# A change to a kernel

A Trainium2 kernel in Tile for eight cores. Each change is traced through the code before it is run; then its result is given, and at the end why.

## The inputs

From the reference program:

~~~python
D_MODEL = 1024
BATCH = 1
SEQ = 2048
DEPTH = 1
GRID_W = 64
CTX_LEN = 256
N_FOURIER_GROUPS = 4
FOURIER_GROUP_DIM = 128
FOURIER_WIDTH = N_FOURIER_GROUPS * FOURIER_GROUP_DIM
NA_HEADS = 8
HEAD_DIM = 64
NA_WIDTH = NA_HEADS * HEAD_DIM
IN_WIDTH = FOURIER_WIDTH + 3 * NA_WIDTH
WIN_ROWS = 8
WIN_COLS = 16
N_BRANCHES = 2
D_FF = 4 * D_MODEL
ROPE_THETA = 10000.0
NORM_EPS = 1e-6
N_MOD = 6
kernel_name = "hybrid_fourier_natten_dit_block"
_drawn_inputs = setup_float32
def setup_float32(seed: int = 0) -> dict:
    key = jax.random.key(0)
    ks = jax.random.split(key, 20)
    nrm = lambda k, shape, s: jax.random.normal(k, shape, jnp.float32) * s
    return {
        "x": nrm(ks[0], (BATCH, SEQ, D_MODEL), 1.0),
        "c": nrm(ks[1], (BATCH, D_MODEL), 1.0),
        "ctx": nrm(ks[2], (BATCH, CTX_LEN, D_MODEL), 1.0),
        "c_ctx": nrm(ks[3], (D_MODEL,), 1.0),
        "w_ada": nrm(ks[4], (DEPTH, D_MODEL, N_MOD * D_MODEL), D_MODEL ** -0.5),
        "b_ada": nrm(ks[5], (DEPTH, N_MOD * D_MODEL), 0.02),
        "norm1_g": 1.0 + nrm(ks[6], (DEPTH, D_MODEL), 0.02),
        "norm2_g": 1.0 + nrm(ks[7], (DEPTH, D_MODEL), 0.02),
        "w_in": nrm(ks[8], (DEPTH, D_MODEL, IN_WIDTH), D_MODEL ** -0.5),
        "q_norm_g": 1.0 + nrm(ks[9], (DEPTH, HEAD_DIM), 0.02),
        "k_norm_g": 1.0 + nrm(ks[10], (DEPTH, HEAD_DIM), 0.02),
        "rpb": nrm(ks[11], (DEPTH, NA_HEADS, 2 * WIN_ROWS - 1, 2 * WIN_COLS - 1), 0.1),
        "w_branch_gate": nrm(ks[12], (DEPTH, D_MODEL, N_BRANCHES * D_MODEL), D_MODEL ** -0.5),
        "w_fourier_out": nrm(ks[13], (DEPTH, FOURIER_WIDTH, D_MODEL), FOURIER_WIDTH ** -0.5),
        "w_attn_out": nrm(ks[14], (DEPTH, NA_WIDTH, D_MODEL), NA_WIDTH ** -0.5),
        "w_out": nrm(ks[15], (DEPTH, D_MODEL, D_MODEL), D_MODEL ** -0.5),
        "w_mlp1": nrm(ks[16], (DEPTH, D_MODEL, D_FF), D_MODEL ** -0.5),
        "w_mlp2": nrm(ks[17], (DEPTH, D_FF, D_MODEL), D_FF ** -0.5),
    }
def setup_float32(seed=0):
    import zlib
    import numpy as np
    out = dict(_drawn_inputs(seed))
    spreads = {}
    factors = {'norm1_g': 8.0, 'norm2_g': 3.38, 'q_norm_g': 8.0, 'k_norm_g': 8.0, 'rpb': 8.0}
    for name, (base, spread) in spreads.items():
        noise = np.random.default_rng([zlib.crc32(name.encode()), seed]).standard_normal(out[name].shape)
        drawn = base * np.exp(spread * noise) if base else spread * noise
        out[name] = __import__('jax').numpy.asarray(drawn.astype(out[name].dtype))
    for name, factor in factors.items():
        out[name] = (out[name] * factor).astype(out[name].dtype)
    return out
def setup_inputs():
    return {k: jnp.asarray(v).astype(jnp.bfloat16) for k, v in setup_float32(0).items()}
~~~

## The kernel

This version passes the check below.

~~~python
import numpy as np
import concourse.bass as bass
from concourse import mybir
BF = mybir.dt.bfloat16
F16 = mybir.dt.float16
F32 = mybir.dt.float32
ALU = mybir.AluOpType
AF = mybir.ActivationFunctionType
KB = 1024
GROUPS = [list(range(8))]
ENGINES = {getattr(mybir.EngineType, e) for e in ("PE", "SP", "Pool", "DVE", "Activation")}
def input_shard_spec():
    eight = ("core_a", "core_b", "hbm")
    return {
        "ctx": (None, eight, None),
        "rpb": (None, eight, None, None),
    }
def _tables():
    p = np.arange(128)
    ident = np.eye(128, dtype=np.float16)
    block = (p[:, None] // 16 == p[None, :] // 16).astype(np.float16)
    d = np.arange(128)[:, None]
    rt = np.concatenate(
        [np.cos(2 * np.pi * d * np.arange(65)[None] / 128), np.sin(2 * np.pi * d * np.arange(1, 64)[None] / 128)], 1
    ) / 16.0
    ones = np.ones((128, 128), np.float16)
    q, key = p, np.arange(64)
    c = q % 64
    a = q // 64
    cs = np.clip(c - 8, 0, 48)
    col_ok = (key[None] >= cs[:, None]) & (key[None] < cs[:, None] + 16)
    colmask = np.where(col_ok, 0.0, -30000.0)
    rho = np.arange(9)
    row_ok = (rho[None] >= a[:, None]) & (rho[None] < a[:, None] + 8)
    inner = np.where(row_ok[:, :, None] & col_ok[:, None, :], 0.0, -30000.0).reshape(128, 576)
    consts = np.concatenate([ident, block, rt, ones], 1).astype(np.float16)
    masks = np.concatenate([colmask, inner], 1).astype(np.float16)
    loc = 2 * p[:, None] + np.arange(2)[None]
    n = (loc // 128 * 1024 + loc % 128)[:, None, :] + 128 * np.arange(8)[None, :, None]
    k = 128 * np.arange(8)[:, None] + np.arange(128)[None]
    ang = 2 * np.pi * ((n[None, :, :, :, None] * k[:, None, None, None, :]) % 2048) / 2048
    cs_t = (np.stack([np.cos(ang), np.sin(ang)], 4) / 32.0).reshape(8, 128, 4096).astype(np.float16)
    i = p % 16
    freq = 10000.0 ** (-(2.0 * i) / 32.0)
    rope = np.zeros((8, 128, 2, 68), np.float16)
    for r in range(8):
        ang = freq[:, None] * np.concatenate([2 * r + np.array([0, 1, 16, 17]), np.arange(64)])[None]
        rope[r, :, 0], rope[r, :, 1] = np.cos(ang), np.sin(ang)
    flip = np.zeros((128, 128), np.float16)
    flip[p, a * 64 + 63 - c] = 1.0
    return consts, masks, cs_t, rope, flip
def kernel(tc, ins, outs):
    nc = tc.nc
    consts_np, masks_np, cs_np, rope_np, flip_np = _tables()
    t_consts = nc.inline_tensor(consts_np, name="t_consts")
    t_masks = nc.inline_tensor(masks_np, name="t_masks")
    t_cs = nc.inline_tensor(cs_np, name="t_cs")
    t_rope = nc.inline_tensor(rope_np, name="t_rope")
    t_flip = nc.inline_tensor(flip_np, name="t_flip")
    w_in = ins["w_in"][0].rearrange("(k p) n -> p k n", p=128)
    w_gate = ins["w_branch_gate"][0].rearrange("(k p) n -> p k n", p=128)
    w_fo = ins["w_fourier_out"][0].rearrange("(k p) n -> p k n", p=128)
    w_ao = ins["w_attn_out"][0].rearrange("(k p) n -> p k n", p=128)
    w_out = ins["w_out"][0].rearrange("(k p) n -> p k n", p=128)
    w_1 = ins["w_mlp1"][0].rearrange("(k p) n -> p k n", p=128)
    w_2 = ins["w_mlp2"][0].rearrange("(k p) n -> p k n", p=128)
    w_ada = ins["w_ada"][0].rearrange("(p k) n -> p k n", k=8)
    b_ada = ins["b_ada"]
    out = outs[0][0].rearrange("(t r p) n -> p r t n", r=8, t=2)
    with (
        tc.sbuf_pool(name="sb", bufs=1) as pool,
        tc.psum_pool(name="ps", bufs=1) as pp,
        tc.tile_pool(name="dr", bufs=1, space=bass.MemoryType.DRAM) as dpool,
        tc.manual_schedule(engines=ENGINES),
    ):
        cnt = [0]
        def S(name, shape, dt, off):
            cnt[0] += 1
            return pool.tile(shape, dt, name=f"{name}_{cnt[0]}", offset=int(off * KB))
        def mm(shape, dt=F32):
            return pp.tile(shape, dt, name="mm", tag="mm", bufs=3)
        def big(shape, dt=F32):
            return pp.tile(shape, dt, name="big", tag="big", bufs=2)
        def aux(shape, dt=F32):
            return pp.tile(shape, dt, name="aux", tag="aux", bufs=1)
        def after(inst, other, why):
            tc.add_manual_dep(
                inst.ins, other.ins.name,
                mybir.DependencyInfo(mybir.DependencyClass.Sync, mybir.DependencyReason.DATA), reason=why,
            )
        chain = []
        def load(dst, src, behind=None):
            d = nc.sync.dma_start(out=dst, in_=src)
            if behind is not None:
                after(d, behind, "the exchange goes first")
            elif len(chain) >= 2:
                after(d, chain[-2], "short DMA queue")
            chain.append(d)
            return d
        xt = S("xt", [128, 2, 1024], BF, 160)
        hxT = S("hxT", [128, 8, 288], F16, 164)
        qT = S("qT", [128, 8, 256], F16, 168.5)
        kT = S("kT", [128, 8, 288], F16, 172.5)
        vT = S("vT", [64, 8, 288], F16, 177)
        th = S("th", [128, 16, 256], F16, 181.5)
        cst = S("cst", [128, 512], F16, 189.5)
        ident, block, rtab, ones = (cst[:, 128 * i : 128 * i + 128] for i in range(4))
        msk = S("msk", [128, 640], F16, 190.5)
        colmask, inner = msk[:, 0:64], msk[:, 64:640]
        yrecv = S("yrecv", [128, 2, 8, 64], F16, 59)
        pall = S("pall", [128, 8, 2, 512], F16, 112)
        sm = 62.0
        ad1 = S("ad1", [128, 4], F32, sm)
        ad1all = S("ad1all", [128, 8, 2, 2], F32, sm + 0.125)
        ad2 = S("ad2", [128, 4], F32, sm + 0.25)
        ad2all = S("ad2all", [128, 4, 8], F32, sm + 0.375)
        sT = S("sT", [128, 8, 2], F16, sm + 0.5)
        gn = S("gn", [128, 64], F32, sm + 0.8125)
        gqk = S("gqk", [128, 16], F32, sm + 0.625)
        modA = S("modA", [128, 16], F32, sm + 0.6875)
        st = S("st", [128, 16], F32, sm + 0.75)
        cT = S("cT", [128, 2, 8], BF, sm + 1.125)
        cE = S("cE", [128, 2, 8], F32, sm + 1.1875)
        epsb = S("epsb", [128, 2], F32, sm + 1.25)
        nmx = S("nmx", [128, 16], F32, sm + 1.3125)
        rsum = S("rsum", [128, 32], F32, sm + 1.375)
        gn_r = S("gn_r", [64, 128], BF, sm + 1.5)
        gq_r = S("gq_r", [8, 16], BF, sm + 1.75)
        nc.scalar.dma_start(out=cT[:, 0], in_=ins["c"][0].rearrange("(p k) -> p k", k=8))
        nc.scalar.dma_start(out=cT[:, 1], in_=ins["c_ctx"].rearrange("(p k) -> p k", k=8))
        nc.scalar.preload_act_table_set("natural_log_exp_and_others")
        pid = nc.sync.partition_id()
        wad1 = S("wad1", [128, 8, 256], BF, 64)
        nc.sync.dma_start(out=xt[:, 0], in_=ins["x"][0][bass.ds(pid * 128, 128)])
        nc.sync.dma_start(out=wad1[:], in_=w_ada[:, :, bass.ds(pid * 256, 256)])
        nc.sync.dma_start(out=xt[:, 1], in_=ins["x"][0][bass.ds(pid * 128 + 1024, 128)])
        ct = S("ct", [32, 1024], BF, 128)
        rp = S("rp", [15, 128], BF, 56)
        rps = S("rps", [15, 31], BF, 56.25)
        nc.scalar.dma_start(out=ct[:], in_=ins["ctx"][0])
        nc.scalar.dma_start(out=cst[:], in_=t_consts[:, :])
        nc.gpsimd.dma_start(out=gq_r[0:4], in_=ins["q_norm_g"][0].rearrange("(j i) -> j i", j=4))
        nc.gpsimd.dma_start(out=gq_r[4:8], in_=ins["k_norm_g"][0].rearrange("(j i) -> j i", j=4))
        nc.gpsimd.dma_start(out=gn_r[0:8], in_=ins["norm1_g"][0].rearrange("(r c) -> r c", r=8))
        nc.gpsimd.dma_start(out=gn_r[8:16], in_=ins["norm2_g"][0].rearrange("(r c) -> r c", r=8))
        nc.gpsimd.dma_start(out=gn_r[16:64], in_=b_ada[0].rearrange("(r c) -> r c", r=48))
        nc.gpsimd.memset(qT[64:128], 0.0)
        nc.gpsimd.memset(kT[64:128], 0.0)
        win = {}
        for idx, g in enumerate((2, 1, 3, 0)):
            win[g] = S("win", [128, 8, 512], BF, 8 * idx)
        chain.append(nc.sync.dma_start(out=win[2][:, 4:8], in_=w_in[:, 4:8, 1024:1536]))
        rope = S("rope", [128, 2, 68], F16, 157)
        nc.sync.dma_start(out=rope[:], in_=t_rope[bass.ds(pid, 1)][0])
        nc.sync.dma_start(out=rps[:], in_=ins["rpb"][0, 0])
        zero = S("zero", [128, 512], F16, 133)
        nc.vector.memset(zero[:], 0.0)
        pk = [big([128, 2, 512]) for _ in range(2)]
        def warm(n, first=False):
            for i in range(n):
                for j in range(4):
                    if first and i == 0 or n > 1 or j == i % 4:
                        nc.tensor.matmul(
                            pk[j // 2][:, j % 2], lhsT=zero[:, 0:128], rhs=zero[:], start=first and i == 0, stop=False
                        )
        warm(2, first=True)
        nc.vector.memset(epsb[:, 0:1], 1e-6)
        nc.vector.memset(epsb[:, 1:2], 64e-6)
        with tc.collective(
            replica_groups=GROUPS,
            shared_outs=[ad1all[:], ad2all[:], kT[0:64], vT[:], qT[0:64], pall[:], yrecv[:]],
            sems=7,
        ) as cc:
            s_ad1, s_ad2, s_k, s_q, s_v, s_p, s_y = cc.sems
            nc.scalar.activation(out=cE[:], in_=cT[:], func=AF.Exp, scale=-1.0)
            nc.vector.tensor_scalar(out=cE[:], in0=cE[:], scalar1=1.0, scalar2=None, op0=ALU.add)
            nc.vector.reciprocal(out=cE[:], in_=cE[:])
            nc.vector.tensor_tensor(
                out=sT[:].rearrange("p k c -> p c k"), in0=cE[:], in1=cT[:], op=ALU.mult
            )
            pa = aux([128, 4])
            for m in range(2):
                o = pa[:, 2 * m : 2 * m + 2]
                for k in range(8):
                    nc.tensor.matmul(
                        o, lhsT=wad1[:, k, 128 * m : 128 * m + 128], rhs=sT[:, k], start=k == 0, stop=k == 7
                    )
            nc.vector.tensor_copy(ad1[:], pa[:])
            n = cc.remote_dma_broadcast_einops(
                ad1all[:].rearrange("p r m c -> p r (m c)"), ad1[:], remote_sem=s_ad1, repeat="R p f -> S p R f"
            )
            first = cc.last_trigger
            cc.wait_inc(s_ad1, n, acquire=[ad1all[:]])
            load(win[2][:, 0:4], w_in[:, 0:4, 1024:1536], behind=first)
            load(win[1][:], w_in[:, :, 512:1024])
            load(win[3][:], w_in[:, :, 1536:2048])
            rpd = dpool.tile([15, 128], BF, name="rpd")
            nc.gpsimd.memset(rp[:], 0.0)
            nc.gpsimd.tensor_copy(rp[:, 48:79], rps[:])
            nc.sync.dma_start(out=rpd[:], in_=rp[:])
            load(win[0][:], w_in[:, :, 0:512])
            flip = S("flip", [128, 128], F16, 56.5)
            nc.sync.dma_start(out=flip[:], in_=t_flip[:, :])
            nc.sync.dma_start(out=msk[:], in_=t_masks[:, :])
            tbf = S("tbf", [128, 14, 64], BF, 57)
            for a in range(2):
                src = bass.AP(rpd[:].tensor, rpd[:].offset + (1 - a) * 128, [[1, 64], [128, 14], [1, 64]])
                nc.sync.dma_start(out=tbf[64 * a : 64 * a + 64], in_=src)
            wg = [S("wg", [128, 8, 512], BF, off) for off in (64, 72, 80, 88)]
            load(wg[0][:], w_gate[:, :, 0:512])
            grep = S("grep", [8, 8, 16], BF, 61)
            nc.vector.tensor_copy(grep[:], gq_r[:].unsqueeze(1).to_broadcast([8, 8, 16]))
            pg = aux([128, 72])
            nc.tensor.matmul(pg[:, 0:64], lhsT=gn_r[:], rhs=ident[0:64, 0:64], start=True, stop=True)
            nc.tensor.matmul(
                pg[:, 64:72], lhsT=grep[:].rearrange("p a b -> p (a b)"), rhs=ident[0:8, 0:8], start=True, stop=True
            )
            sq = S("sq", [128, 1024], F16, 130)
            sqx = S("sqx", [128, 1024], F16, 136)
            xh = S("xh", [128, 2, 1024], F16, 132)
            ch = S("ch", [32, 1024], F16, 138)
            nc.scalar.activation(out=sq[:], in_=xt[:, 0], func=AF.Square, accum_out=st[:, 0:1])
            nc.vector.tensor_tensor_reduce(
                out=sqx[:], in0=xt[:, 1], in1=xt[:, 1], scale=1.0, scalar=0.0, op0=ALU.mult, op1=ALU.add,
                accum_out=st[:, 1:2],
            )
            nc.scalar.activation(out=sq[0:32], in_=ct[:], func=AF.Square, accum_out=st[0:32, 2:3])
            nc.vector.tensor_copy(gn[:], pg[:, 0:64])
            for a, b, pn in ((0, 2, 128), (2, 3, 32)):
                nc.scalar.activation(
                    out=st[0:pn, a:b], in_=st[0:pn, a:b], func=AF.Ln, scale=1.0 / 1024, bias=epsb[0:pn, 0:1]
                )
                nc.scalar.activation(out=st[0:pn, a:b], in_=st[0:pn, a:b], func=AF.Exp, scale=-0.5)
            for t in range(2):
                nc.vector.tensor_scalar(
                    out=xh[:, t], in0=xt[:, t], scalar1=st[:, t : t + 1], scalar2=None, op0=ALU.mult
                )
            nc.vector.tensor_scalar(out=ch[:], in0=ct[:], scalar1=st[0:32, 2:3], scalar2=None, op0=ALU.mult)
            px = [mm([128, 4, 256], F16) for _ in range(2)]
            pc = mm([128, 8, 32], F16)
            for t in range(2):
                for k in range(8):
                    nc.tensor.transpose(
                        px[k // 4][:, k % 4, 128 * t : 128 * t + 128], xh[:, t, 128 * k : 128 * k + 128], ident
                    )
            for k in range(8):
                nc.tensor.transpose(pc[:, k], ch[:, 128 * k : 128 * k + 128], ident[0:32, 0:32])
            wperm, tabs = {}, {}
            def permute(g, ks):
                for k in ks:
                    nc.vector.tensor_copy(
                        wperm[g][:, k].rearrange("p j h i -> p h j i"),
                        win[g][:, k].rearrange("p (h j i) -> p h j i", h=8, j=4),
                    )
            for g, off in ((2, 32), (1, 40)):
                wperm[g] = S("wperm", [128, 8, 4, 8, 16], BF, off)
            permute(2, range(4, 8))
            shf = ad1all[:, 0:4].rearrange("p r m c -> p (r m) c")
            scl = ad1all[:, 4:8].rearrange("p r m c -> p (r m) c")
            adl = ad1all[:].rearrange("p r m c -> p (r m) c")
            nc.vector.tensor_tensor(
                out=adl, in0=adl, in1=gn[:, 16:32].unsqueeze(2).to_broadcast([128, 16, 2]), op=ALU.add
            )
            for c in range(2):
                nc.vector.scalar_tensor_tensor(
                    out=modA[:, 8 * c : 8 * c + 8], in0=scl[:, :, c], scalar=1.0, in1=gn[:, 0:8],
                    op0=ALU.add, op1=ALU.mult,
                )
            hc = S("hc", [128, 8, 32], F32, 140)
            nc.vector.tensor_tensor(
                out=hc[:], in0=pc[:], in1=modA[:, 8:16].unsqueeze(2).to_broadcast([128, 8, 32]), op=ALU.mult
            )
            nc.vector.tensor_tensor(
                out=hxT[:, :, 256:288], in0=hc[:], in1=shf[:, :, 1:2].to_broadcast([128, 8, 32]), op=ALU.add
            )
            for k in range(4):
                nc.vector.tensor_scalar(
                    out=hxT[:, k, 0:256], in0=px[0][:, k], scalar1=modA[:, k : k + 1], scalar2=shf[:, k, 0:1],
                    op0=ALU.mult, op1=ALU.add,
                )
                nc.scalar.activation(
                    out=hxT[:, 4 + k, 0:256], in_=px[1][:, k], func=AF.Identity, scale=modA[:, 4 + k : 5 + k],
                    bias=shf[:, 4 + k, 0:1],
                )
            permute(2, range(4))
            nc.vector.tensor_copy(gqk[:, 0:4], pg[:, 64:68])
            nc.vector.tensor_scalar(out=gqk[:, 4:8], in0=pg[:, 68:72], scalar1=8.0, scalar2=None, op0=ALU.mult)
            nc.vector.tensor_scalar(out=gqk[:, 8:16], in0=gqk[:, 0:8], scalar1=-1.0, scalar2=None, op0=ALU.mult)
            permute(1, range(8))
            pat = "R (S i) j c -> S (i j) R c"
            def tables(w):
                T0 = S("T0", [128, 4, 256], F16, 48 + 4 * w)
                T1 = S("T1", [128, 4, 256], F16, 50 + 4 * w)
                for a in range(2):
                    for T, jj, src, neg in ((T0, 0, 0, 0), (T0, 1, 1, 1), (T1, 0, 1, 0), (T1, 1, 0, 0)):
                        j = 2 * a + jj
                        if a:
                            angle = rope[:, src, 4:68].unsqueeze(1).to_broadcast([128, 4, 64])
                        else:
                            angle = rope[:, src, 0:4].unsqueeze(2).to_broadcast([128, 4, 64])
                        o = T[:, j].rearrange("p (r c) -> p r c", r=4)
                        gain = gqk[:, 8 * neg + 4 * w + j : 8 * neg + 4 * w + j + 1]
                        if w:
                            nc.scalar.activation(out=o, in_=angle, func=AF.Copy, scale=gain)
                        else:
                            nc.gpsimd.tensor_scalar(out=o, in0=angle, scalar1=gain, scalar2=None, op0=ALU.mult)
                tabs[w] = (T0, T1)
            tables(1)
            tables(0)
            vr = S("vr", [128, 4, 288], F16, 150)
            def project_v(j):
                ps = mm([128, 288])
                for k in range(8):
                    nc.tensor.matmul(
                        ps[:], lhsT=win[3][:, k].rearrange("p (q j) -> p j q", j=4)[:, j], rhs=hxT[:, k],
                        start=k == 0, stop=k == 7,
                    )
                nc.scalar.copy(vr[:, j], ps[:])
                if j == 3:
                    n = cc.remote_dma_broadcast_einops(vT[:], vr[:], remote_sem=s_v, rearrange=pat)
                    cc.wait_inc(s_v, n, acquire=[vT[:]])
            def project(w, g):
                nt = 288 if w else 256
                raw = S("raw", [128, 4, nt], F16, 128 if w else 130.5)
                sqk = S("sqk", [128, 4, nt], BF, 133 if w else 135.5)
                wp = wperm[g][:].rearrange("p k j h i -> p k j (h i)")
                if w:
                    for k in (4, 5, 6, 7, 0, 1, 2, 3):
                        for j in range(4):
                            nc.tensor.matmul(
                                pk[j // 2][:, j % 2, 0:nt], lhsT=wp[:, k, j], rhs=hxT[:, k, 0:nt],
                                start=False, stop=k == 3,
                            )
                    for h in range(2):
                        rh = raw[:, 2 * h : 2 * h + 2]
                        nc.scalar.copy(rh, pk[h][:, :, 0:nt])
                        nc.vector.tensor_tensor(out=sqk[:, 2 * h : 2 * h + 2], in0=rh, in1=rh, op=ALU.mult)
                    return raw, sqk, nt
                for j in range(4):
                    ps = mm([128, nt])
                    for k in range(8):
                        nc.tensor.matmul(ps[:], lhsT=wp[:, k, j], rhs=hxT[:, k, 0:nt], start=k == 0, stop=k == 7)
                    nc.scalar.copy(raw[:, j], ps[:])
                    if j == 0:
                        rotate(1, *kp)
                    nc.vector.tensor_tensor(out=sqk[:, j], in0=raw[:, j], in1=raw[:, j], op=ALU.mult)
                return raw, sqk, nt
            def rotate(w, raw, sqk, nt):
                pss = aux([128, nt])
                for j in range(4):
                    nc.tensor.matmul(pss[:], lhsT=block, rhs=sqk[:, j], start=j == 0, stop=j == 3)
                lnv = S("lnv", [128, nt], F32, 138)
                rst = S("rst", [128, nt], F16, 139.25 if w else 140)
                nc.scalar.activation(out=lnv[:], in_=pss[:], func=AF.Ln, bias=epsb[:, 1:2])
                nc.scalar.activation(out=rst[:], in_=lnv[:], func=AF.Exp, scale=-0.5)
                T0, T1 = tabs[w]
                ro = S("ro", [128, 2, 2, nt], F16, 141 if w else 143.5)
                for hf, T in ((0, T0), (1, T1)):
                    m0 = S("m0", [128, 4, 256], F16, 146 + 2 * hf)
                    nc.vector.tensor_tensor(out=m0[:], in0=raw[:, :, 0:256], in1=T[:], op=ALU.mult)
                    mv = m0[:].rearrange("p (a b) t -> p a b t", b=2)
                    nc.vector.tensor_tensor(out=ro[:, :, hf, 0:256], in0=mv[:, :, 0], in1=mv[:, :, 1], op=ALU.add)
                if w:
                    for j in range(4):
                        nc.vector.tensor_scalar(
                            out=ro[:, j // 2, j % 2, 256:288], in0=raw[:, j, 256:288],
                            scalar1=gqk[:, 4 + j : 5 + j], scalar2=None, op0=ALU.mult,
                        )
                rv = ro[:].rearrange("p a b t -> p (a b) t")
                nc.vector.tensor_tensor(
                    out=rv, in0=rv, in1=rst[:].unsqueeze(1).to_broadcast([128, 4, nt]), op=ALU.mult
                )
                if w:
                    n = cc.remote_dma_broadcast_einops(kT[0:64], rv, remote_sem=s_k, rearrange=pat)
                    cc.wait_inc(s_k, n, acquire=[kT[0:64]])
                else:
                    n = cc.remote_dma_broadcast_einops(qT[0:64], rv, remote_sem=s_q, rearrange=pat)
                    cc.wait_inc(s_q, n, acquire=[qT[0:64]])
            fT = S("fT", [128, 4, 256], F16, 152.5)
            def four(g):
                ps = mm([128, 256])
                for k in range(8):
                    nc.tensor.matmul(
                        ps[:], lhsT=win[0][:, k, 128 * g : 128 * g + 128], rhs=hxT[:, k, 0:256],
                        start=k == 0, stop=k == 7,
                    )
                nc.scalar.copy(fT[:, g], ps[:])
            def gate(m):
                ps = mm([128, 256])
                for k in range(8):
                    nc.tensor.matmul(
                        ps[:], lhsT=wg[m // 4][:, k, 128 * (m % 4) : 128 * (m % 4) + 128], rhs=hxT[:, k, 0:256],
                        start=k == 0, stop=k == 7,
                    )
                nc.scalar.activation(out=th[:, m], in_=ps[:], func=AF.Tanh, scale=0.5)
            bE = {}
            bI = S("bI", [128, 832], F16, 0)
            def bias_tables():
                ptb = big([128, 2, 8, 64])
                for h in range(2):
                    nc.tensor.matmul(
                        ptb[:, h, 0:7].rearrange("p a b -> p (a b)"), lhsT=flip[:],
                        rhs=tbf[:, 7 * h : 7 * h + 7].rearrange("p a b -> p (a b)"), start=True, stop=True,
                    )
                tb = S("tb", [128, 14, 64], F16, 20)
                nc.scalar.copy(tb[:].rearrange("p (h a) b -> p h a b", h=2), ptb[:, :, 0:7])
                for e, (t, i0) in enumerate(((0, 6), (1, 4), (14, 2), (15, 0))):
                    bE[t] = S("bE", [128, 768], F16, 1.75 + 1.5 * e)
                    nc.vector.memset(bE[t][:, 512:768], 0.0)
                    nc.vector.tensor_tensor(
                        out=bE[t][:, 0:512].rearrange("p (a b) -> p a b", a=8), in0=tb[:, i0 : i0 + 8],
                        in1=colmask.unsqueeze(1).to_broadcast([128, 8, 64]), op=ALU.add,
                    )
                nc.vector.memset(bI[:, 512:768], 0.0)
                for c0, c1, i0 in ((0, 512, 0), (512, 576, 768)):
                    nc.vector.tensor_tensor(
                        out=bI[:, i0 : i0 + c1 - c0],
                        in0=tb[:, 2 + c0 // 64 : 2 + c1 // 64].rearrange("p a b -> p (a b)"), in1=inner[:, c0:c1],
                        op=ALU.add,
                    )
            kp = project(1, 2)
            qp = project(0, 1)
            project_v(0)
            rotate(0, *qp)
            for j in range(1, 4):
                project_v(j)
            bias_tables()
            four(0)
            four(1)
            four(2)
            four(3)
            pq = S("pq", [128, 2, 512], F16, 155)
            for t in range(2):
                ps = mm([128, 4, 128])
                for g in range(4):
                    nc.tensor.matmul(
                        ps[:, g], lhsT=fT[:, g].rearrange("p (m e) -> p e m", e=2)[:, t], rhs=rtab,
                        start=True, stop=True,
                    )
                nc.scalar.copy(pq[:, t, 0:260].rearrange("p (g l) -> p g l", g=4), ps[:, :, 0:65])
                nc.vector.tensor_copy(pq[:, t, 260:512].rearrange("p (g l) -> p g l", g=4), ps[:, :, 65:128])
            n = cc.remote_dma_broadcast_einops(pall[:], pq[:], remote_sem=s_p, repeat="R p a f -> S p R a f")
            cc.wait_inc(s_p, n, acquire=[pall[:]])
            p_sent = cc.last_trigger
            load(wg[1][:], w_gate[:, :, 512:1024], behind=p_sent)
            wad2 = S("wad2", [128, 8, 512], BF, 104)
            load(wad2[:], w_ada[:, :, bass.ds(pid * 512 + 2048, 512)])
            csb = S("csb", [128, 8, 2, 2, 128], F16, 96)
            load(csb[:].rearrange("p a b c d -> p (a b c d)"), t_cs[bass.ds(pid, 1)][0])
            load(wg[2][:], w_gate[:, :, 1024:1536])
            load(wg[3][:], w_gate[:, :, 1536:2048])
            fo = S("fo", [128, 4, 1024], BF, 128)
            load(fo[:], w_fo)
            ao = S("ao", [128, 4, 1024], BF, 136)
            load(ao[:], w_ao)
            wo = S("wo", [128, 8, 1024], BF, 144)
            for h in range(2):
                load(wo[:, :, 512 * h : 512 * h + 512], w_out[:, :, 512 * h : 512 * h + 512])
            yout = S("yout", [128, 16, 64], F16, 27)
            live = {}
            prs = [S("pr", [128, 896], F16, 16 + 1.75 * i) for i in range(2)]
            for pr in prs:
                nc.gpsimd.memset(pr[:, 832:896], 0.0)
            def geom(t):
                edge = t in bE
                return edge, 768 if edge else 832, min(max(t - 2, 0), 12)
            def score(t):
                edge, nk, b0 = geom(t)
                bias = bE[t] if edge else bI
                ps = big([128, 1024])
                qs = qT[:, t % 8, 128 * (t // 8) : 128 * (t // 8) + 128]
                cuts = [b0, 8, b0 + 4] if b0 < 8 < b0 + 4 else [b0, b0 + 4]
                for u0, u1 in zip(cuts, cuts[1:]):
                    h, r0 = u0 // 8, u0 % 8
                    nc.tensor.matmul(
                        ps[:, 128 * (u0 - b0) : 128 * (u1 - b0)], lhsT=qs,
                        rhs=kT[:, r0 : r0 + u1 - u0, 128 * h : 128 * h + 128], start=True, stop=True,
                    )
                if not edge:
                    h, r0 = (b0 + 4) // 8, (b0 + 4) % 8
                    nc.tensor.matmul(
                        ps[:, 768:832], lhsT=qs, rhs=kT[:, r0, 128 * h : 128 * h + 64], start=True, stop=True
                    )
                nc.tensor.matmul(ps[:, 512:768], lhsT=qs, rhs=kT[:, :, 256:288], start=True, stop=True)
                sc = S("sc", [128, 832], F32, 8 + 3.5 * (t % 2))
                nc.vector.tensor_tensor_reduce(
                    out=sc[:, 0:nk], in0=ps[:, 0:nk], in1=bias[:, 0:nk], scale=-1.0, scalar=3.0e38, op0=ALU.add,
                    op1=ALU.min, accum_out=nmx[:, t : t + 1],
                )
                pr = prs[t % 2]
                nc.scalar.activation(
                    out=pr[:, 0:nk], in_=sc[:, 0:nk], func=AF.Exp, scale=-1.0, bias=nmx[:, t : t + 1],
                    accum_out=rsum[:, t : t + 1],
                )
                live[t] = pr
            vtok = S("vtok", [128, 18, 64], F16, 24)
            pv = mm([128, 16, 64], F16)
            pv2 = aux([128, 2, 64], F16)
            for u in range(16):
                nc.tensor.transpose(
                    pv[:, u], vT[:, u % 8, 128 * (u // 8) : 128 * (u // 8) + 128], ident[0:64, 0:64]
                )
            vc = S("vc", [64, 8, 32], F16, 36)
            nc.vector.tensor_copy(vc[:], vT[:, :, 256:288])
            for u in range(2):
                nc.tensor.transpose(
                    pv2[:, u], vc[:, 4 * u : 4 * u + 4].rearrange("d r t -> d (r t)"), ident[0:64, 0:64]
                )
            nc.vector.tensor_copy(vtok[:, 0:16], pv[:])
            nc.vector.tensor_copy(vtok[:, 16:18], pv2[:])
            def flip_p(t):
                edge, nk, b0 = geom(t)
                pr = live[t]
                pt = mm([128, 7, 128], F16)
                nu = 6 if edge else 7
                for u in range(nu):
                    nc.tensor.transpose(pt[:, u], pr[:, 128 * u : 128 * u + 128], ident)
                pT = S("pT", [128, 7, 128], F16, 19.5 + 1.75 * (t % 2))
                nc.vector.tensor_copy(pT[:, 0:nu], pt[:, 0:nu])
                live[t] = pT
            def values(t):
                edge, nk, b0 = geom(t)
                pT = live.pop(t)
                units = [b0, b0 + 1, b0 + 2, b0 + 3, 16, 17] + ([] if edge else [b0 + 4])
                if t % 8 == 0:
                    live["y"] = aux([128, 8, 64])
                pys = live["y"]
                for u, vi in enumerate(units):
                    nc.tensor.matmul(
                        pys[:, t % 8], lhsT=pT[:, u], rhs=vtok[:, vi], start=u == 0, stop=u == len(units) - 1
                    )
                nc.vector.reciprocal(out=rsum[:, 16 + t : 17 + t], in_=rsum[:, t : t + 1])
                nc.vector.tensor_scalar(
                    out=yout[:, t], in0=pys[:, t % 8], scalar1=rsum[:, 16 + t : 17 + t], scalar2=None, op0=ALU.mult
                )
            score(0)
            score(1)
            gate(0)
            eo = [S("eo", [128, 512], F16, 29 + e) for e in range(2)]
            yfT = S("yfT", [128, 4, 256], F16, 32)
            def seq(e):
                ps = mm([128, 512])
                for h, (c0, c1) in enumerate(((0, 260), (260, 512))):
                    for r in range(8):
                        nc.tensor.matmul(
                            ps[:, c0:c1], lhsT=csb[:, r, e, h], rhs=pall[:, r, e, c0:c1], start=r == 0, stop=r == 7
                        )
                nc.scalar.copy(eo[e][:], ps[:])
            def spread(t):
                ab = S("ab", [128, 512], F16, 34 + t)
                nc.vector.tensor_tensor(
                    out=ab[:], in0=eo[0][:], in1=eo[1][:], op=ALU.subtract if t else ALU.add
                )
                A = ab[:, 0:260].rearrange("p (g l) -> p g l", g=4)
                B = ab[:, 260:512].rearrange("p (g l) -> p g l", g=4)
                yf = S("yf", [128, 4, 128], F16, 36 + t)
                nc.vector.tensor_copy(yf[:, :, 0:65:64], A[:, :, 0:65:64])
                nc.vector.tensor_tensor(out=yf[:, :, 1:64], in0=A[:, :, 1:64], in1=B, op=ALU.subtract)
                full = yf[:]
                rev = bass.AP(full.tensor, full.offset + 127, [full.ap[0], [128, 4], [-1, 63]])
                nc.vector.tensor_tensor(out=rev, in0=A[:, :, 1:64], in1=B, op=ALU.add)
                return yf
            def flip_y(t, yf):
                pt = mm([128, 4, 128], F16)
                for g in range(4):
                    nc.tensor.transpose(pt[:, g], yf[:, g], ident)
                nc.scalar.copy(yfT[:, :, 128 * t : 128 * t + 128], pt[:])
            uf = S("uf", [128, 8, 256], F16, 40)
            def merge_f(m):
                ps = mm([128, 256])
                for k in range(4):
                    nc.tensor.matmul(
                        ps[:], lhsT=fo[:, k, 128 * m : 128 * m + 128], rhs=yfT[:, k], start=k == 0, stop=k == 3
                    )
                nc.vector.scalar_tensor_tensor(
                    out=uf[:, m], in0=th[:, m], scalar=1.0, in1=ps[:], op0=ALU.add, op1=ALU.mult
                )
            gb = S("gb", [128, 2, 1024], F32, 48)
            dg = [S("dg", [128, 8, 128], F16, 44 + 2 * w) for w in range(2)]
            def diagonal(w):
                col, f = ((0, 0.5), (3, 1.0))[w]
                for k in range(8):
                    nc.gpsimd.tensor_scalar(
                        out=dg[w][:, k], in0=ident, scalar1=ad2all[:, col, k : k + 1], scalar2=f, op0=ALU.mult,
                        op1=ALU.mult,
                    )
            def gains(w):
                for h in range(2):
                    ps = mm([128, 512])
                    nc.tensor.matmul(
                        ps[:], lhsT=ones, rhs=dg[w][:, 4 * h : 4 * h + 4].rearrange("p a b -> p (a b)"),
                        start=True, stop=True,
                    )
                    nc.scalar.copy(gb[:, w, 512 * h : 512 * h + 512], ps[:])
            mod2 = S("mod2", [128, 8], F32, 61.5)
            def finish_ada():
                a2 = ad2all[:].rearrange("p m k -> p (m k)")
                nc.vector.tensor_tensor(out=a2, in0=a2, in1=gn[:, 32:64], op=ALU.add)
                nc.vector.scalar_tensor_tensor(
                    out=mod2[:], in0=ad2all[:, 2], scalar=1.0, in1=gn[:, 8:16], op0=ALU.add, op1=ALU.mult
                )
            def ada2():
                pa = mm([128, 8])
                for m in range(4):
                    o = pa[:, 2 * m : 2 * m + 2]
                    for k in range(8):
                        nc.tensor.matmul(
                            o, lhsT=wad2[:, k, 128 * m : 128 * m + 128], rhs=sT[:, k], start=k == 0, stop=k == 7
                        )
                nc.vector.tensor_copy(ad2[:], pa[:].rearrange("p (m c) -> p m c", c=2)[:, :, 0])
                n = cc.remote_dma_broadcast_einops(
                    ad2all[:].rearrange("p m (h f) -> p (m h) f", h=2), ad2[:], remote_sem=s_ad2,
                    repeat="R p f -> S p R f",
                )
                cc.wait_inc(s_ad2, n, acquire=[ad2all[:]])
            fill = {t: [lambda t=t: gate(t + 1)] for t in range(15)}
            fill[15] = []
            yfs = {}
            fill[5].append(ada2)
            fill[6].append(lambda: seq(0))
            fill[7].append(lambda: seq(1))
            fill[8].append(lambda: yfs.update({0: spread(0), 1: spread(1)}))
            fill[9].append(lambda: flip_y(0, yfs[0]))
            fill[10] += [lambda: flip_y(1, yfs[1]), finish_ada]
            fill[11].append(lambda: diagonal(0))
            fill[12].append(lambda: diagonal(1))
            fill[14].append(lambda: merge_f(0))
            fill[15].append(lambda: merge_f(1))
            for t in range(16):
                flip_p(t)
                for f in fill[t]:
                    f()
                if t < 14:
                    score(t + 2)
                values(t)
            n = cc.remote_dma_broadcast_einops(
                yrecv[:], yout[:], remote_sem=s_y, rearrange="R p (a S) f -> S p a R f"
            )
            cc.wait_inc(s_y, n, acquire=[yrecv[:]])
            y_sent = cc.last_trigger
            w1, w2 = [], {}
            for g in range(8):
                w1.append(S("w1", [128, 8, 512], BF, (64, 72, 96, 112, 120, 80, 104, 88)[g]))
                load(w1[g][:], w_1[:, :, 512 * g : 512 * g + 512], behind=y_sent if g == 4 else None)
            nc.scalar.preload_act_table_set("natural_log_exp_and_others")
            for m in range(2, 6):
                merge_f(m)
            gains(0)
            gains(1)
            yaT = S("yaT", [128, 4, 256], F16, 38)
            for t in range(2):
                pt = mm([128, 4, 128], F16)
                for g in range(4):
                    nc.tensor.transpose(
                        pt[:, g], yrecv[:, t, 2 * g : 2 * g + 2].rearrange("p a b -> p (a b)"), ident
                    )
                (nc.scalar.copy if t else nc.vector.tensor_copy)(yaT[:, :, 128 * t : 128 * t + 128], pt[:])
            merge_f(6)
            merge_f(7)
        mg = S("mg", [128, 8, 256], F16, 168.5)
        for m in range(8):
            ps = mm([128, 256])
            for k in range(4):
                nc.tensor.matmul(
                    ps[:], lhsT=ao[:, k, 128 * m : 128 * m + 128], rhs=yaT[:, k], start=k == 0, stop=k == 3
                )
            ua = S("ua", [128, 256], F16, 36 + 0.5 * (m % 2))
            nc.vector.scalar_tensor_tensor(
                out=ua[:], in0=th[:, 8 + m], scalar=1.0, in1=ps[:], op0=ALU.add, op1=ALU.mult
            )
            nc.vector.tensor_tensor(out=mg[:, m], in0=uf[:, m], in1=ua[:], op=ALU.add)
        x2 = S("x2", [128, 2, 1024], F16, 172.5)
        h2T = S("h2T", [128, 8, 256], F16, 164)
        aT = [S("aT", [128, 8, 256], BF, 128 + 4 * q) for q in range(4)]
        for g in range(8):
            h, q = g // 4, g % 4
            w2[g] = S("w2", [128, 8, 512], BF, (0, 8, 16, 24, 32, 40, 144, 152)[g])
            load(w2[g][:], w_2[:, 8 * q : 8 * q + 8, 512 * h : 512 * h + 512])
        def hidden(m, t0, t1):
            nt = t1 - t0
            ps = mm([128, nt])
            for k in range(8):
                nc.tensor.matmul(
                    ps[:], lhsT=w1[m // 4][:, k, 128 * (m % 4) : 128 * (m % 4) + 128], rhs=h2T[:, k, t0:t1],
                    start=k == 0, stop=k == 7,
                )
            rl = S("rl", [128, 256], BF, 186.5 + 0.5 * (m % 2))
            nc.scalar.activation(out=rl[:, 0:nt], in_=ps[:], func=AF.Relu)
            nc.vector.tensor_tensor(out=aT[m // 8][:, m % 8, t0:t1], in0=rl[:, 0:nt], in1=rl[:, 0:nt], op=ALU.mult)
        def wout(t, c0, c1, slot, between=None):
            ps = big([128, c1 - c0])
            for k in range(8):
                nc.tensor.matmul(
                    ps[:], lhsT=mg[:, k, 128 * t : 128 * t + 128], rhs=wo[:, k, c0:c1], start=k == 0, stop=k == 7
                )
            of = S("of", [128, c1 - c0], F16, 180.5 + c0 / 512)
            nc.vector.tensor_tensor(out=of[:], in0=ps[:], in1=gb[:, 0, c0:c1], op=ALU.mult)
            if between is not None:
                between()
            nc.vector.tensor_tensor(out=x2[:, t, c0:c1], in0=of[:], in1=xt[:, t, c0:c1], op=ALU.add)
            sq = S("sq2", [128, c1 - c0], F16, 176.5 + 2 * t + c0 / 512)
            nc.scalar.activation(
                out=sq[:], in_=x2[:, t, c0:c1], func=AF.Square, accum_out=st[:, 3 + slot : 4 + slot]
            )
        def norm(t, slots):
            c = 3 + slots[0]
            for e in slots[1:]:
                nc.vector.tensor_tensor(
                    out=st[:, c : c + 1], in0=st[:, c : c + 1], in1=st[:, 3 + e : 4 + e], op=ALU.add
                )
            r_ = st[:, 10 + t : 11 + t]
            nc.scalar.activation(out=r_, in_=st[:, c : c + 1], func=AF.Ln, scale=1.0 / 1024, bias=epsb[:, 0:1])
            nc.scalar.activation(out=r_, in_=r_, func=AF.Exp, scale=-0.5)
        xh2 = [S("xh2", [128, 1024], F16, 182.5 + 2 * t) for t in range(2)]
        def scaled(t):
            nc.vector.tensor_scalar(
                out=xh2[t][:], in0=x2[:, t], scalar1=st[:, 10 + t : 11 + t], scalar2=None, op0=ALU.mult
            )
        def flip_x(t):
            pt = [mm([128, 4, 128], F16) for _ in range(2)]
            for k in range(8):
                nc.tensor.transpose(pt[k // 4][:, k % 4], xh2[t][:, 128 * k : 128 * k + 128], ident)
            return pt
        def shift(t, pt):
            for k in range(4):
                nc.vector.tensor_scalar(
                    out=h2T[:, k, 128 * t : 128 * t + 128], in0=pt[0][:, k], scalar1=mod2[:, k : k + 1],
                    scalar2=ad2all[:, 1, k : k + 1], op0=ALU.mult, op1=ALU.add,
                )
                j = 4 + k
                nc.scalar.activation(
                    out=h2T[:, j, 128 * t : 128 * t + 128], in_=pt[1][:, k], func=AF.Identity,
                    scale=mod2[:, j : j + 1], bias=ad2all[:, 1, j : j + 1],
                )
        def hidden_tok(t, g):
            ps = big([128, 512])
            for k in range(8):
                nc.tensor.matmul(
                    ps[:], lhsT=h2T[:, k, 128 * t : 128 * t + 128], rhs=w1[g][:, k], start=k == 0, stop=k == 7
                )
            rt = S("rt", [128, 512], BF, 56 + g)
            nc.scalar.activation(out=rt[:], in_=ps[:], func=AF.Relu)
            at = S("at", [128, 512], BF, (187.5 if t else 58) + g)
            nc.vector.tensor_tensor(out=at[:], in0=rt[:], in1=rt[:], op=ALU.mult)
            toks[t, g] = at
        def flip_a(t):
            for g in range(2):
                pt = mm([128, 4, 128], BF)
                for u in range(4):
                    nc.tensor.transpose(pt[:, u], toks[t, g][:, 128 * u : 128 * u + 128], identb)
                nc.vector.tensor_copy(aT[0][:, 4 * g : 4 * g + 4, 128 * t : 128 * t + 128], pt[:])
        toks = {}
        identb = S("identb", [128, 128], BF, 61.25)
        nc.vector.tensor_copy(identb[:], ident)
        wout(0, 0, 512, 0)
        wout(0, 512, 1024, 1)
        norm(0, (0, 1))
        wout(1, 0, 512, 2, between=lambda: scaled(0))
        wout(1, 512, 768, 3)
        pa = flip_x(0)
        wout(1, 768, 1024, 4, between=lambda: shift(0, pa))
        norm(1, (2, 3, 4))
        scaled(1)
        hidden_tok(0, 0)
        pb = flip_x(1)
        shift(1, pb)
        hidden_tok(0, 1)
        hidden_tok(1, 0)
        flip_a(0)
        hidden_tok(1, 1)
        for m in range(8, 10):
            hidden(m, 0, 256)
        flip_a(1)
        for m in range(10, 32):
            hidden(m, 0, 256)
        pieces = [(0, 0, 512, 0), (0, 0, 512, 1), (1, 0, 512, 0), (1, 0, 256, 1), (1, 256, 512, 1)]
        orecv = [S("orecv", [128, 8, c1 - c0], BF, 64 + 8 * q) for q, (_, c0, c1, _) in enumerate(pieces)]
        with tc.collective(replica_groups=GROUPS, shared_outs=[o[:] for o in orecv], sems=5) as cc:
            for q, (h, c0, c1, t) in enumerate(pieces):
                ps = big([128, c1 - c0])
                for k in range(32):
                    nc.tensor.matmul(
                        ps[:], lhsT=aT[k // 8][:, k % 8, 128 * t : 128 * t + 128],
                        rhs=w2[4 * h + k // 8][:, k % 8, c0:c1], start=k == 0, stop=k == 31,
                    )
                cs_ = slice(512 * h + c0, 512 * h + c1)
                of = S("of", [128, c1 - c0], F32, 56 + 2 * (q % 2))
                nc.vector.tensor_tensor(out=of[:], in0=ps[:], in1=gb[:, 1, cs_], op=ALU.mult)
                ob = S("ob", [128, c1 - c0], BF, 104 + q)
                nc.vector.tensor_tensor(out=ob[:], in0=of[:], in1=x2[:, t, cs_], op=ALU.add)
                n = cc.remote_dma_broadcast_einops(orecv[q][:], ob[:], remote_sem=cc.sems[q], repeat="R p f -> S p R f")
                cc.wait_inc(cc.sems[q], n, acquire=[orecv[q][:]])
                nc.sync.dma_start(out=out[:, :, t, cs_], in_=orecv[q][:])
~~~

## The check

Each version is built for the chip and then run in the instruction-level simulator with its race detector on. The run must end, and the outputs must be finite and agree with the reference within bounds. A version can fail by a data race, a semaphore race, a deadlock, NaN or inf, wrong values, a read of memory that it has not written, or a refusal by the build. The simulator fills memory that was never written with NaN and refuses most reads of bytes that still belong to an earlier tile. Tile gives a tile its slot at its first write; tiles of one tag take their slots in the order in which the code first writes them, while other ready work may be reordered; a deadlock over slots is found when the kernel is built.

## Change 1, to the kernel above

~~~diff
--- before.py
+++ after.py
@@ -153,17 +153,18 @@
         rope = S("rope", [128, 2, 68], F16, 157)
         nc.sync.dma_start(out=rope[:], in_=t_rope[bass.ds(pid, 1)][0])
         nc.sync.dma_start(out=rps[:], in_=ins["rpb"][0, 0])
-        zero = S("zero", [128, 512], F16, 133)
+        zero = S("zero", [128, 512], F16, 150)
         nc.vector.memset(zero[:], 0.0)
         pk = [big([128, 2, 512]) for _ in range(2)]
-        def warm(n, first=False):
-            for i in range(n):
-                for j in range(4):
-                    if first and i == 0 or n > 1 or j == i % 4:
-                        nc.tensor.matmul(
-                            pk[j // 2][:, j % 2], lhsT=zero[:, 0:128], rhs=zero[:], start=first and i == 0, stop=False
-                        )
-        warm(2, first=True)
+        warmed = [0]
+        def warm(n):
+            for _ in range(n):
+                j = warmed[0] % 4
+                nc.tensor.matmul(
+                    pk[j // 2][:, j % 2], lhsT=zero[:, 0:128], rhs=zero[:], start=warmed[0] < 4, stop=False
+                )
+                warmed[0] += 1
+        warm(15)
         nc.vector.memset(epsb[:, 0:1], 1e-6)
         nc.vector.memset(epsb[:, 1:2], 64e-6)
         with tc.collective(
@@ -215,6 +216,7 @@
             nc.tensor.matmul(
                 pg[:, 64:72], lhsT=grep[:].rearrange("p a b -> p (a b)"), rhs=ident[0:8, 0:8], start=True, stop=True
             )
+            warm(7)
             sq = S("sq", [128, 1024], F16, 130)
             sqx = S("sqx", [128, 1024], F16, 136)
             xh = S("xh", [128, 2, 1024], F16, 132)
@@ -245,6 +247,7 @@
                     )
             for k in range(8):
                 nc.tensor.transpose(pc[:, k], ch[:, 128 * k : 128 * k + 128], ident[0:32, 0:32])
+            warm(5)
             wperm, tabs = {}, {}
             def permute(g, ks):
                 for k in ks:
@@ -319,6 +322,7 @@
                 if j == 3:
                     n = cc.remote_dma_broadcast_einops(vT[:], vr[:], remote_sem=s_v, rearrange=pat)
                     cc.wait_inc(s_v, n, acquire=[vT[:]])
+                    load(wg[1][:], w_gate[:, :, 512:1024], behind=cc.last_trigger)
             def project(w, g):
                 nt = 288 if w else 256
                 raw = S("raw", [128, 4, nt], F16, 128 if w else 130.5)
@@ -442,9 +446,8 @@
             n = cc.remote_dma_broadcast_einops(pall[:], pq[:], remote_sem=s_p, repeat="R p a f -> S p R a f")
             cc.wait_inc(s_p, n, acquire=[pall[:]])
             p_sent = cc.last_trigger
-            load(wg[1][:], w_gate[:, :, 512:1024], behind=p_sent)
             wad2 = S("wad2", [128, 8, 512], BF, 104)
-            load(wad2[:], w_ada[:, :, bass.ds(pid * 512 + 2048, 512)])
+            load(wad2[:], w_ada[:, :, bass.ds(pid * 512 + 2048, 512)], behind=p_sent)
             csb = S("csb", [128, 8, 2, 2, 128], F16, 96)
             load(csb[:].rearrange("p a b c d -> p (a b c d)"), t_cs[bass.ds(pid, 1)][0])
             load(wg[2][:], w_gate[:, :, 1024:1536])
@@ -548,17 +551,17 @@
                 nc.scalar.copy(eo[e][:], ps[:])
             def spread(t):
                 ab = S("ab", [128, 512], F16, 34 + t)
-                nc.vector.tensor_tensor(
+                nc.gpsimd.tensor_tensor(
                     out=ab[:], in0=eo[0][:], in1=eo[1][:], op=ALU.subtract if t else ALU.add
                 )
                 A = ab[:, 0:260].rearrange("p (g l) -> p g l", g=4)
                 B = ab[:, 260:512].rearrange("p (g l) -> p g l", g=4)
                 yf = S("yf", [128, 4, 128], F16, 36 + t)
-                nc.vector.tensor_copy(yf[:, :, 0:65:64], A[:, :, 0:65:64])
-                nc.vector.tensor_tensor(out=yf[:, :, 1:64], in0=A[:, :, 1:64], in1=B, op=ALU.subtract)
+                nc.gpsimd.tensor_copy(yf[:, :, 0:65:64], A[:, :, 0:65:64])
+                nc.gpsimd.tensor_tensor(out=yf[:, :, 1:64], in0=A[:, :, 1:64], in1=B, op=ALU.subtract)
                 full = yf[:]
                 rev = bass.AP(full.tensor, full.offset + 127, [full.ap[0], [128, 4], [-1, 63]])
-                nc.vector.tensor_tensor(out=rev, in0=A[:, :, 1:64], in1=B, op=ALU.add)
+                nc.gpsimd.tensor_tensor(out=rev, in0=A[:, :, 1:64], in1=B, op=ALU.add)
                 return yf
             def flip_y(t, yf):
                 pt = mm([128, 4, 128], F16)
@@ -620,10 +623,10 @@
             fill[6].append(lambda: seq(0))
             fill[7].append(lambda: seq(1))
             fill[8].append(lambda: yfs.update({0: spread(0), 1: spread(1)}))
-            fill[9].append(lambda: flip_y(0, yfs[0]))
-            fill[10] += [lambda: flip_y(1, yfs[1]), finish_ada]
-            fill[11].append(lambda: diagonal(0))
-            fill[12].append(lambda: diagonal(1))
+            fill[9].append(finish_ada)
+            fill[10].append(lambda: diagonal(0))
+            fill[11].append(lambda: flip_y(0, yfs[0]))
+            fill[12] += [lambda: flip_y(1, yfs[1]), lambda: diagonal(1)]
             fill[14].append(lambda: merge_f(0))
             fill[15].append(lambda: merge_f(1))
             for t in range(16):
@@ -698,10 +701,12 @@
             if between is not None:
                 between()
             nc.vector.tensor_tensor(out=x2[:, t, c0:c1], in0=of[:], in1=xt[:, t, c0:c1], op=ALU.add)
-            sq = S("sq2", [128, c1 - c0], F16, 176.5 + 2 * t + c0 / 512)
-            nc.scalar.activation(
-                out=sq[:], in_=x2[:, t, c0:c1], func=AF.Square, accum_out=st[:, 3 + slot : 4 + slot]
-            )
+            if slot is not None:
+                c0 = c0 // 512 * 512
+                sq = S("sq2", [128, 512], F16, 176.5 + 2 * t + c0 / 512)
+                nc.scalar.activation(
+                    out=sq[:], in_=x2[:, t, c0 : c0 + 512], func=AF.Square, accum_out=st[:, 3 + slot : 4 + slot]
+                )
         def norm(t, slots):
             c = 3 + slots[0]
             for e in slots[1:]:
@@ -756,10 +761,10 @@
         wout(0, 512, 1024, 1)
         norm(0, (0, 1))
         wout(1, 0, 512, 2, between=lambda: scaled(0))
-        wout(1, 512, 768, 3)
+        wout(1, 512, 768, None)
         pa = flip_x(0)
-        wout(1, 768, 1024, 4, between=lambda: shift(0, pa))
-        norm(1, (2, 3, 4))
+        wout(1, 768, 1024, 3, between=lambda: shift(0, pa))
+        norm(1, (2, 3))
         scaled(1)
         hidden_tok(0, 0)
         pb = flip_x(1)
@@ -773,9 +778,9 @@
         flip_a(1)
         for m in range(10, 32):
             hidden(m, 0, 256)
-        pieces = [(0, 0, 512, 0), (0, 0, 512, 1), (1, 0, 512, 0), (1, 0, 256, 1), (1, 256, 512, 1)]
-        orecv = [S("orecv", [128, 8, c1 - c0], BF, 64 + 8 * q) for q, (_, c0, c1, _) in enumerate(pieces)]
-        with tc.collective(replica_groups=GROUPS, shared_outs=[o[:] for o in orecv], sems=5) as cc:
+        pieces = [(h, c0, c0 + 256, t) for h in range(2) for c0 in (0, 256) for t in range(2)]
+        orecv = [S("orecv", [128, 8, c1 - c0], BF, 64 + 4 * q) for q, (_, c0, c1, _) in enumerate(pieces)]
+        with tc.collective(replica_groups=GROUPS, shared_outs=[o[:] for o in orecv], sems=8) as cc:
             for q, (h, c0, c1, t) in enumerate(pieces):
                 ps = big([128, c1 - c0])
                 for k in range(32):
~~~

### Trace

1. The hunks, in order.
   - `zero` moves from 133 to 150 KB. `warm` is rewritten with a running counter `warmed`, and `warm(15)` replaces `warm(2, first=True)`. It writes the four `pk` banks (tag `big`).
   - `warm(7)` is added after the `pg` matmuls, and `warm(5)` after the `pc` transposes.
   - The `wg[1]` load (72..80 KB) moves to the end of `project_v(3)`, behind `cc.last_trigger`. `wad2` now waits for `p_sent`.
   - `spread` moves from Vector to GpSimd (`ab`, `yf`). `finish_ada`, `diagonal` and `flip_y` change fill slots.
   - `wout` with `slot=None` skips the square, and one square covers 512 columns. `norm(1, (2, 3))` replaces three slots.
   - `pieces` becomes eight pieces of 256 columns, `orecv` sits at `64 + 4 * q`, and there are eight semaphores.

2. Does `zero` at 150 KB stay alive until its last reader? It is 512 × 2 = 1024 B, so it covers 150..151 KB. `xh` covers 132..136 KB, so the old place would have been overwritten before `warm(7)`. Near 150 KB lie `m0` (146..148 and 148..150), `vr` (2304 B, 150..152.25), `fT` (from 152.5) and `wo` (144..160, loaded much later). `vr` is first written by `nc.scalar.copy(vr[:, j], ps[:])` in `project_v(0)`. The last reader of `zero` is `warm(5)`, issued on TensorE before `project`. The `ps` that feeds `vr` comes from later TensorE matmuls, and Tile tracks the write after read, so the overlap has an order in both program and data.

3. Is the accumulation into `pk` still based on zero? Each `pk[j // 2][:, j % 2]` is 512 fp32 = 2 KiB, one bank. Calls 0..3 have `start=warmed[0] < 4`, hence True for j = 0, 1, 2, 3, once per bank. Calls 4..14 add zero. `warm(7)` starts at j = 15 % 4 = 3 and `warm(5)` at 22 % 4 = 2, all with start False. The total is 27, and no bank gets a second clear. By the Trainium skill's PSUM page, `first_mm` clears the bits of the whole bank and a matmul without it adds where the bit is set. All 512 columns then hold 0 with the bit set, and `project(1, 2)` with `start=False` adds onto 0 over `0:nt`. The values are unchanged.

4. Can the added `warm` calls block on a slot? They write only `pk`, which holds both `big` slots until `project(1, 2)`. The next `big` tile is `ptb` in `bias_tables`, after the copies from `pk`. `pg` and `px` use other tags, and no other engine reads `pk` during the warms. No new wait points backwards.

5. `wg[1]` load. `wg` is built before `project_v` is called. Bytes 72..80 KB have no earlier tile: `wad1` covers 64..68 and `wg[0]` 64..72. Could the sync queue stall for ever on the v trigger? Every sync load printed earlier (`win`, `msk`, `tbf`, `wg[0]` and others) stands before it in the queue; the v send reads `vr`, made from `win[3]` and `hxT`, and in Pool's order it follows the k and q sends, whose loads are earlier too. Nothing it needs is queued behind it. The chain afterwards is wg0, wg1, wad2 (behind `p_sent`), csb (waits for wg1), wg2 (waits for wad2). Each dependency points to an earlier entry.

6. `spread` on GpSimd. The operands `eo`, `ab` and `yf` are all SBUF F16; PSUM is read only by `nc.scalar.copy(eo[e][:], ps[:])`. That satisfies the rule that GpSimd cannot reach PSUM. Do consecutive Pool instructions race across cores? The skill's GPSIMD page warns only of partitions that a different core wrote. Here each partition reads its own `ab` row, so the same core wrote it. The output `rev` runs from element 127 with step -1 for 63 elements, 127..65, inside the 128-wide row; indices 0, 64, 1..63 and 65..127 fill all of `yf`. The Trainium skill does not say that a negative step is barred on GpSimd, so a small doubt about the build stays.

7. Bytes of `spread`: `ab` at 34..36 KB and `yf` at 36..38. Older tiles there are `wperm[2]` (32..40) and `vc` (36..36.5), whose readers precede the main loop. `yaT` (38..40) does not touch them, and `ua` (36..37) comes after `flip_y`.

8. The fill order. `ada2` is at 5, `finish_ada` at 9, `diagonal(0)` at 10, `flip_y(0)` at 11, `flip_y(1)` and `diagonal(1)` at 12, `merge_f(0)` at 14. `finish_ada` reads `ad2all` after `cc.wait_inc(s_ad2, ...)`, and both diagonals read the finished table. `dg` at 44..48 KB lies over `wperm[1]`, which is finished. Could Pool, TensorE and Vector form a cycle? Pool runs the two spreads (needing ACT copies from fills 6 and 7), then `diagonal(0)` (needing Vector at fill 9). Vector at 9 needs the ad2 exchange started at 5 on every core. TensorE at 11 needs the spread. Every edge runs to an earlier fill. The `mm` tiles of iteration 11 are `pt`, gate's `ps` and flip_y's `pt`: three slots, each drained by Vector or ACT without needing a later TensorE instruction.

9. `wout`. For (1, 512, 768, None), `of` is 512 B at 181.5. For (1, 768, 1024, 3), `of` is at 182..182.5, just under `xh2` at 182.5. Then c0 becomes 512, and `sq` is 1 KB at 179.5..180.5, reading `x2[:, 1, 512:1024]`. Both halves were written, the first by the preceding call. `of` and the addition use the original c0, since the reassignment comes later. `norm(1, (2, 3))` sums st[5] and st[6], the two written columns; st[7] is no longer read.

10. `pieces`. q = 0 is (0, 0, 256, 0), q = 1 is (0, 0, 256, 1), q = 3 is (0, 256, 512, 1), q = 7 is (1, 256, 512, 1). `cs_` covers 0:256, 256:512, 512:768 and 768:1024 for both t, so every output element is written once. `orecv` is 8 × 256 × 2 = 4096 B, at 64..96 KB, over `w1[0]`, `w1[1]`, `w1[5]` and `w1[7]`. Does a peer write there while `hidden` still reads `w1[7]`? Piece 3 already lay at 88 KB over the same weights, and all eight buffers are named in `shared_outs`; the entry handshake is not printed. `ob` is 512 B at 104+q, up to 111.5, inside finished `w1[6]`. `of` is 1 KB at 56 or 58. `sems=8` matches indices 0..7, each with one exchange, so no increment can meet another piece's wait. `ps` of 256 columns fits a bank.

11. Weighing. No fault was reached. The riskiest new access is the repeated read of `zero` at 150 KB beside `vr`, closed by `nc.scalar.copy(vr[:, j], ps[:])`, which follows all warm matmuls on TensorE. What remains is the builder's view of the reversed GpSimd output and of eight semaphores. The version is forecast to pass.

Verdict before the run: it passes the check (chance of passing: 87 in 100).

### Result

The version passed the check.

## Why change 1 passed

A near version deadlocked:

~~~text
concourse.bass_interp.DeadlockException: Deadlock detected!
Tile xh_46_240 (needed by I-250, InstTensorScalarPtr from kernel.py::237) is waiting for a slot of tag 'offset=135168 bytes=4096 bufs=1 align_bytes=32' of pool 'sb' (bufs=1); live tiles on the bytes of that tag's free slots: zero_36_159.
If tiles on the same bytes must be live at the same time, give one of them other bytes, for example with offset= or a larger ring window.
Core 0, ins I-251, InstTensorScalarPtr from kernel.py::237 deadlocked waiting for instruction I-250, InstTensorScalarPtr from kernel.py::237 to start in instruction I-251
[cut]
~~~

From that version to this one:

~~~diff
--- before.py
+++ after.py
@@ -154,5 +154,5 @@
         nc.sync.dma_start(out=rope[:], in_=t_rope[bass.ds(pid, 1)][0])
         nc.sync.dma_start(out=rps[:], in_=ins["rpb"][0, 0])
-        zero = S("zero", [128, 512], F16, 133)
+        zero = S("zero", [128, 512], F16, 150)
         nc.vector.memset(zero[:], 0.0)
         pk = [big([128, 2, 512]) for _ in range(2)]
@@ -779,7 +779,7 @@
         for m in range(10, 32):
             hidden(m, 0, 256)
-        pieces = [(0, 0, 512, 0), (0, 0, 512, 1), (1, 0, 512, 0), (1, 0, 256, 1), (1, 256, 512, 1)]
-        orecv = [S("orecv", [128, 8, c1 - c0], BF, 64 + 8 * q) for q, (_, c0, c1, _) in enumerate(pieces)]
-        with tc.collective(replica_groups=GROUPS, shared_outs=[o[:] for o in orecv], sems=5) as cc:
+        pieces = [(h, c0, c0 + 256, t) for h in range(2) for c0 in (0, 256) for t in range(2)]
+        orecv = [S("orecv", [128, 8, c1 - c0], BF, 64 + 4 * q) for q, (_, c0, c1, _) in enumerate(pieces)]
+        with tc.collective(replica_groups=GROUPS, shared_outs=[o[:] for o in orecv], sems=8) as cc:
             for q, (h, c0, c1, t) in enumerate(pieces):
                 ps = big([128, c1 - c0])
~~~

The riskiest place is the lifetime of `zero`. The added `warm(7)` and `warm(5)` still read it as `lhsT=zero[:, 0:128], rhs=zero[:]`, `warm(5)` after `xh` and the transposes. `zero = S("zero", [128, 512], F16, 150)` puts its 1024 bytes at 150..151 KB. The first later tile there is `vr` (150..152.25 KB), first written in `project_v(0)`, which the code issues after every `warm` call, so its slot waits only for TensorE work already ahead of it.

The near version kept offset 133. `xh` is 4096 bytes at 132 KB (135168), over those bytes. Its message says `xh_46_240` waits for a slot while `zero_36_159` is live. The rule, from the message and the rule that a tile takes its slot at its first write: `xh` could not be written until `zero` was released, and `zero` is released after its last reader. `warm(5)` stands behind the transposes of `xh` (and of `ch`, also made on Vector after `xh`) on TensorE, so each waited for the other. That `warm(5)` is the blocking reader is likely; the message names only the two tiles. In the earlier kernel `warm(2, first=True)` was the only reader and came before `xh`.

The near diff also splits `pieces`; the message does not point there.

The trace in hindsight. Step 2 decided it: it places `zero` at 150..151 KB, ends its reads at `warm(5)` and finds `vr` as the next writer. It says the old place "would have been overwritten"; false: Tile holds `xh` back until `zero` is released, so the build deadlocked. Its "before `warm(7)`" is wrong as well: the code writes `xh` after `warm(7)`, and only `warm(5)` comes later than `xh`. Step 10's "Piece 3 already lay at 88 KB over the same weights" is right for `w1[7]`; the entry handshake it rests on is not printed. The pass settles the doubts about the reversed GpSimd output and eight semaphores for build and simulator, not for the chip.

To carry over. When a change adds later readers of a tile at a fixed offset, check that no tile on the same bytes must be first written before those readers, above all one whose result the engine needs ahead of them.
